# A change to a kernel

A Trainium2 kernel in raw Bass. Each change is traced through the code before it is run; then its result is given, and at the end why.

## The inputs

From the reference program:

~~~python
D_MODEL = 1024
BATCH = 1
SEQ = 256
DEPTH = 2
EPS = 1e-6
ROPE_THETA = 10000.0
N_BRANCH = 3
LRU_WIDTH = 512
LRU_BLOCKS = 8
LRU_BLOCK = LRU_WIDTH // LRU_BLOCKS
LRU_CONV = 4
LRU_C = 8.0
RET_HEADS = 8
RET_DK = 64
RET_DV = 64
RET_CHUNK = 128
MLA_HEADS = 8
MLA_Q_RANK = 384
MLA_KV_RANK = 256
MLA_NOPE = 64
MLA_ROPE = 32
MLA_V = 64
ATTN_BLOCK = 128
D_FF = 2816
FFN_CONV = 3
IN_SIZES = (LRU_WIDTH, LRU_WIDTH,
            RET_HEADS * RET_DK, RET_HEADS * RET_DK, RET_HEADS * RET_DV, RET_HEADS * RET_DV,
            MLA_Q_RANK, MLA_KV_RANK, MLA_ROPE,
            N_BRANCH * D_MODEL)
N_IN = (2 * LRU_WIDTH + 2 * RET_HEADS * RET_DK + 2 * RET_HEADS * RET_DV
        + MLA_Q_RANK + MLA_KV_RANK + MLA_ROPE + N_BRANCH * D_MODEL)
kernel_name = "hybrid_lru_retention_mla_convglu"
~~~

The reference program's inputs, by name, type and shape:

~~~text
x: float32 [1, 256, 1024]
c: float32 [1, 1024]
positions: int32 [1, 256]
ada_w: float32 [2, 1024, 6144]
ada_b: float32 [2, 6144]
mix_pre_g: float32 [2, 1024]
mix_post_g: float32 [2, 1024]
w_in: float32 [2, 1024, 6816]
lru_conv_w: float32 [2, 4, 512]
lru_conv_b: float32 [2, 512]
lru_wa: float32 [2, 8, 64, 64]
lru_ba: float32 [2, 512]
lru_wx: float32 [2, 8, 64, 64]
lru_bx: float32 [2, 512]
lru_lambda: float32 [2, 512]
lru_wo: float32 [2, 512, 1024]
ret_wo: float32 [2, 512, 1024]
mla_q_norm_g: float32 [2, 384]
mla_w_uq: float32 [2, 384, 768]
mla_kv_norm_g: float32 [2, 256]
mla_w_ukv: float32 [2, 256, 1024]
mla_wo: float32 [2, 512, 1024]
w_out: float32 [2, 1024, 1024]
ffn_pre_g: float32 [2, 1024]
ffn_post_g: float32 [2, 1024]
ffn_w_up: float32 [2, 1024, 5632]
ffn_conv_w: float32 [2, 3, 5632]
ffn_conv_b: float32 [2, 5632]
ffn_w_down: float32 [2, 2816, 1024]
~~~

## The kernel

This version passes the check below. Parts that the changes do not touch are left out, as marked.

~~~python
from contextlib import ExitStack
import numpy as np
import concourse.bass as bass
from concourse import mybir
P = 128
F32 = mybir.dt.float32
F32R = mybir.dt.float32r
I32 = mybir.dt.int32
ACT = mybir.ActivationFunctionType
ALU = mybir.AluOpType
AX_X = mybir.AxisListType.X
EPS = 1e-6
# ... lines 13 to 15 left out
HEADS = 8
TINY = 2.0 ** -115
# ... lines 18 to 21 left out
    def at(self, l, k):
        return l * self.n + k
def constants(seq):
    f = np.arange(P)
    ident = np.eye(P)
    same_head = (f[:, None] // 64 == f[None, :] // 64).astype(np.float64)
    center = ident - same_head / 64.0
    mean64 = same_head / 64.0
    ones = np.ones((P, P))
    def rotation(dim):
        half = dim // 2
        r = np.zeros((P, P))
        for m in range(P):
            if m % dim < half:
                r[m + half, m] = -1.0
            else:
                r[m - half, m] = 1.0
        return r
# ... lines 40 to 43 left out
    decay = [np.where(diff >= 0, np.exp(np.maximum(diff, 0) * g), 0.0) * 64 ** -0.5 for g in log_gamma]
    diag = np.where(np.arange(P)[None, :] <= np.arange(P)[:, None], 0.0, -1e30)
    mask = np.concatenate([diag, np.zeros((P, P)), diag], axis=1)
# ... lines 47 to 53 stand in the diff
    T = A["x"].shape[1]
    DK = D // P
    TC = T // P
    FF = A["ffn_w_down"].shape[1]
    NFF = FF // P
    W = A["lru_wo"].shape[1]
    WK = W // P
    QR = A["mla_w_uq"].shape[1]
    KVR = A["mla_w_ukv"].shape[1]
    QK, KVK = QR // P, KVR // P
    DQK = A["mla_w_uq"].shape[2] // HEADS
    NCONST = consts.shape[1]
    assert (D, T, FF, W, QR, KVR, DQK) == (1024, 256, 2816, 512, 384, 256, 96)
    SCALE = DQK ** -0.5
# ... lines 68 to 76 left out
    J = {}
    def block(name, src, k, cols):
        J[name] = len(mixer_blocks)
# ... lines 80 to 117 left out
        before = [b for b in range(j) if SLOT[b] == SLOT[j]]
        return before[-1] if before else max(b for b in range(NB) if SLOT[b] == SLOT[j]) - NB
    ctx = ExitStack()
    with ctx:
        def sb(name, shape, dt=F32):
            return ctx.enter_context(nc.sbuf_tensor(name, shape, dt))
        def sem(name):
            return ctx.enter_context(nc.semaphore(name))
        def sig(name, per_layer):
            return Sig(sem(name), per_layer)
        PS = ctx.enter_context(nc.psum_tensor("banks", [P, 8, 512], F32))
# ... lines 129 to 133 left out
        h32 = sb("h32", [P, DK, T])
# ... lines 135 to 139 left out
        grow = sb("grow", [P, D])
        cst = sb("cst", [P, NCONST])
        NPAR = 2 * P + 6 * DK
        cosr, sinr = sb("cosr", [P, T]), sb("sinr", [P, T])
# ... lines 144 to 146 left out
        mod = sb("mod", [P, 24])
        hscale = sb("hscale", [P, DK])
# ... lines 149 to 154 stand in the diff
        CD = sb("CD", [P, 8, T])
        EF = sb("EF", [P, 8, T])
        tmp = sb("tmp", [P, 5, T])
        lat = sb("lat", [P, 5, T])
        pbuf = sb("pbuf", [P, 2, 384])
        ptb = sb("ptb", [P, 2, 384])
        kr = sb("kr", [P, T])
        rot_tmp = pbuf[:].rearrange("p a b -> p (a b)")[:, 0:2 * T].rearrange("p (a b) -> p a b", a=2)
        rs2 = ptb[:, :, 0:T]
        decays = grow[:].rearrange("p (a b) -> p a b", b=T)
        oa_hi, oa_lo = sb("oa_hi", [P, 4, T], F32R), sb("oa_lo", [P, 4, T], F32R)
        ob_hi, ob_lo = sb("ob_hi", [P, 5, T], F32R), sb("ob_lo", [P, 5, T], F32R)
        wbd = sb("wbd", [P, 2, 4, P])
# ... lines 168 to 176 stand in the diff
        mask = piece(c0 + HEADS * T, 3 * P)
# ... lines 178 to 193 left out
        def pc(name, i=0, n=1):
            return cur[:, col[name] + i:col[name] + i + n]
# ... lines 196 to 208 left out
        ang_ready, trig_ready = sem("ang_ready"), sem("trig_ready")
# ... lines 210 to 215 left out
        tick, sp_tick = sem("pool_tick"), sem("sp_tick")
# ... lines 217 to 221 left out
        n_tp, n_ha, n_hd, n_hi, n_lo = sig("n_tp", 8), sig("n_ha", 4), sig("n_hd", 4), sig("n_hi", 4), sig("n_lo", 4)
# ... lines 223 to 244 stand in the diff
        kt_ps, kt_t, kt_c, kt_sum, kt = sig("kt_ps", 1), sig("kt_t", 1), sig("kt_c", 1), sig("kt_sum", 1), sig("kt", 2)
        qt_ps, qt_t, qt_c, qt = sig("qt_ps", 4), sig("qt_t", 4), sig("qt_c", 4), sig("qt", 4)
        s_ps, s_m, s_max, s_neg = sig("s_ps", 8), sig("s_m", 8), sig("s_max", 8), sig("s_neg", 8)
        s_e, s_rc, s_n, s_tp, s_tev, s_av = (sig(n, 8) for n in ("s_e", "s_rc", "s_n", "s_tp", "s_tev", "s_av"))
        m_ohi, m_olo = sig("m_ohi", 2), sig("m_olo", 2)
        my_ps, mg_ps = sig("my_ps", 6), sig("mg_ps", 6)
        mg_th, mg_y, m_acc = sig("mg_th", 12), sig("mg_y", 12), sig("m_acc", 12)
# ... lines 252 to 259 left out
            return raw_in[SLOT[j]]
# ... lines 261 to 267 stand in the diff
        def kv_parts(t, j, packed):
# ... lines 269 to 279 left out
        def _(sp):
# ... lines 281 to 291 left out
            with sp.Fori(0, L) as l:
                for j, (src, k, cols) in enumerate(mixer_blocks):
                    sp.wait_ge(lo_ready.s, lo_ready.at(l, RING + previous(j) + 1))
                    if j == 2:
                        sp.wait_ge(ada0_sum, 4)
# ... lines 297 to 304 stand in the diff
                                sp.dma_start(wbd[64 * b:64 * b + 64, m, :, 64 * b:64 * b + 64], blockw).then_inc(wbd_in.s, 16)
# ... lines 306 to 380 left out
        def _(act):
# ... lines 382 to 413 left out
            def split_block(l, j):
                if j == J[("c", 2)]:
                    r = block_shape(raw, j)
                    d = w_hi[:, SLOT[j], :].rearrange("p (k n) -> p k n", k=DK)
                    act.wait_ge(slot_in(j).s, slot_in(j).at(l, 16 * (NTH[j] + 1)))
                    act.wait_ge(blk_used.s, blk_used.at(l, RING + previous(j) + 1))
                    A_(d[:, :, 0:P], r[:, :, 0:P], ACT.Copy)
                    A_(d[:, :, P:2 * P].rearrange("p k (q n) -> p k q n", q=4),
                       r[:, :, P:P + 32].unsqueeze(2).to_broadcast([P, DK, 4, 32]), ACT.Copy).then_inc(hi_ready.s, 1)
                elif j == J[("ukv", 0)]:
                    act.wait_ge(slot_in(j).s, slot_in(j).at(l, 16 * (NTH[j] + 1)))
                    act.wait_ge(blk_used.s, blk_used.at(l, RING + previous(j) + 1))
                    for d, r in zip(kv_parts(w_hi, j, True), kv_parts(raw, j, False)):
                        a = A_(d, r, ACT.Copy)
                    a.then_inc(hi_ready.s, 1)
                elif j < NM:
                    split_hi(l, j, block_shape(w_hi, j), block_shape(raw, j))
                else:
                    split_hi(l, j, w_hi[:, SLOT[j], :], raw[:, SLOT[j], :])
# ... lines 433 to 484 left out
            def flat2(t, i):
                return t[:, 2 * i:2 * i + 2, :].rearrange("p a b -> p (a b)")
# ... lines 487 to 492 left out
            with act.Fori(0, L) as l:
                half_start(l, 0, 0)
                act.wait_ge(v_ps.s, v_ps.at(l, 1))
                A_(flat2(CD, 0), PS[:, 6, :], ACT.Copy).then_inc(v_ev.s, 1)
# ... lines 497 to 507 stand in the diff
                        a = A_(EF[:, t, :], PS[:, (3, 1)[i], T * (t % 2):T * (t % 2) + T], ACT.Identity,
                               scale=pc("lru_conv_w", 12 + t), bias=pc("lru_conv_b", t))
                    a.then_inc(lx_c0.s, 1)
                    split_block(l, 9 + i)
                def lru_gates(i):
                    for n in (2 * i, 2 * i + 1):
                        act.wait_ge(lr_ps.s, lr_ps.at(l, n + 1))
                        for b in range(2):
                            t = 2 * (n % 2) + b
# ... lines 517 to 534 stand in the diff
                lru_gates(1)
                act.wait_ge(lr_ev.s, lr_ev.at(l, 1))
                for t in range(4):
                    a = A_(decays[:, t, :], h32[:, 4 + t, :], ACT.Exp, scale=pc("-8sp", t))
                a.then_inc(l_at.s, 1)
# ... lines 540 to 558 stand in the diff
                def ret_out(i):
                    act.wait_ge(rs_av.s, rs_av.at(l, 4 * i + 4))
                    act.wait_ge(cs_ps.s, cs_ps.at(l, 1))
# ... lines 562 to 579 left out
                for i in range(2):
                    act.wait_ge(ry_ps.s, ry_ps.at(l, i + 1))
                    A_(flat2(lat, i), PS[:, (5, 0)[i], :], ACT.Square).then_inc(rv_sq.s, 1)
                q_out(2)
                q_out(3)
# ... lines 585 to 591 stand in the diff
                        dst = CD[0:64, 4 * i + b:4 * i + b + 3:2, :]
# ... lines 593 to 605 stand in the diff
                    act.wait_ge(r_o.s, r_o.at(l, i + 1))
                    A_(flat2(oa_hi, i), flat2(tmp, i), ACT.Copy).then_inc(r_ohi.s, 1)
# ... lines 608 to 612 left out
                def gate(m):
# ... lines 614 to 619 left out
                    A_(flat2(lat, m % 2), PS[:, gate_bank(m), :], ACT.Tanh, scale=0.5).then_inc(mg_th.s, 1)
# ... lines 621 to 629 stand in the diff
                        act.wait_ge(s_av.s, s_av.at(l, h - 1))
                    A_(ptb[:, h % 2, :], PS[:, 1, 0:384], ACT.Copy).then_inc(s_tev.s, 1)
# ... lines 632 to 643 left out
                for m in range(12):
# ... lines 645 to 652 left out
                    if m % 2 == 0:
# ... lines 654 to 659 stand in the diff
# ... lines 660 to 715 left out
        def _(dve):
# ... lines 717 to 784 left out
            def split_block(l, j):
                if j == J[("c", 2)]:
                    r = block_shape(raw, j)
                    h = w_hi[:, SLOT[j], :].bitcast(F32).rearrange("p (k n) -> p k n", k=DK)
                    d = w_lo[:, SLOT[j], :].rearrange("p (k n) -> p k n", k=DK)
                    dve.wait_ge(hi_ready.s, hi_ready.at(l, j + 1))
                    V.tensor_tensor(d[:, :, 0:P], r[:, :, 0:P], h[:, :, 0:P], ALU.subtract)
                    V.tensor_tensor(d[:, :, P:2 * P].rearrange("p k (q n) -> p k q n", q=4),
                                    r[:, :, P:P + 32].unsqueeze(2).to_broadcast([P, DK, 4, 32]),
                                    h[:, :, P:2 * P].rearrange("p k (q n) -> p k q n", q=4),
                                    ALU.subtract).then_inc(lo_ready.s, 1)
                elif j == J[("ukv", 0)]:
                    dve.wait_ge(hi_ready.s, hi_ready.at(l, j + 1))
                    for d, r, h in zip(kv_parts(w_lo, j, True), kv_parts(raw, j, False), kv_parts(w_hi, j, "read")):
                        v = V.tensor_tensor(d, r, h, ALU.subtract)
                    v.then_inc(lo_ready.s, 1)
                elif j < NM:
                    _, k, cols = mixer_blocks[j]
                    n = k * cols
                    s = SLOT[j]
                    split_lo(l, j, w_lo[:, s, 0:n], raw[:, s, 0:n], w_hi[:, s, 0:n].bitcast(F32))
                else:
                    s = SLOT[j]
                    split_lo(l, j, w_lo[:, s, :], raw[:, s, :], w_hi[:, s, :].bitcast(F32))
# ... lines 809 to 882 left out
            def flat2(t, i):
# ... lines 884 to 889 stand in the diff
# ... lines 890 to 893 left out
# ... lines 894 to 916 stand in the diff
# ... lines 917 to 920 left out
                def lru_taps(i):
                    dve.wait_ge(lx_c0.s, lx_c0.at(l, i + 1))
                    for tap in range(3):
                        d = 3 - tap
                        for b in range(2):
# ... lines 926 to 928 left out
                            V.scalar_tensor_tensor(EF[:, t, d:T], PS[:, (3, 1)[i], T * b:T * b + T - d],
                                                   pc("lru_conv_w", 4 * tap + t), EF[:, t, d:T], ALU.mult,
# ... lines 931 to 975 stand in the diff
# ... lines 976 to 994 left out
                def rotary_q(i):
                    dve.wait_ge(qt_ps.s, qt_ps.at(l, i + 1))
                    two = rot_tmp[RR]
                    q2 = AB[RR, 2 * i:2 * i + 2, :]
# ... lines 999 to 1029 stand in the diff
                    b = (3, 5)[h % 2]
                    pb = pbuf[:, h % 2, :]
                    m = mx[:, h % 2, :]
# ... lines 1033 to 1052 stand in the diff
                    if m % 2 == 0:
# ... lines 1054 to 1071 left out
                for m in range(12):
# ... lines 1073 to 1075 left out
                    if m in (5, 8):
                        i = m // 4 - 1
                        dve.wait_ge(m_ohi.s, m_ohi.at(l, i + 1))
                        V.tensor_tensor(flat2(oa_lo, i), PS[:, 2, :], flat2(oa_hi, i).bitcast(F32), ALU.subtract).then_inc(m_olo.s, 1)
                    if m % 2 == 0 and m > 0:
                        split_block(l, j + RING)
# ... lines 1082 to 1093 stand in the diff
                        dve.wait_ge(l_ohi.s, l_ohi.at(l, 1))
                        V.tensor_tensor(ob_lo[:, 0:4, :], EF[:, 4:8, :], ob_hi[:, 0:4, :].bitcast(F32),
                                        ALU.subtract).then_inc(l_olo.s, 1)
# ... lines 1097 to 1155 left out
        def _(pe):
            MM = nc.tensor.matmul
            def mm3(ps, w_pair, a_pair, first, last, weights_move=False):
                (wh, wl), (ah, al) = w_pair, a_pair
                for n, (w, a) in enumerate(((wh, al), (wl, ah), (wh, ah))):
                    lhs, rhs = (a, w) if weights_move else (w, a)
                    ins = MM(ps, lhs, rhs, start=first and n == 0, stop=last and n == 2)
                return ins
# ... lines 1164 to 1194 left out
            def flat2(t, i):
                return t[:, 2 * i:2 * i + 2, :].rearrange("p a b -> p (a b)")
# ... lines 1197 to 1217 left out
            def two_tiles(l, j, bank):
                ready(l, j)
                if j == J[("c", 2)]:
                    wh, wl = (t[:, SLOT[j], :].rearrange("p (k n) -> p k n", k=DK) for t in (w_hi, w_lo))
                else:
                    wh, wl = weights(j)
                for b in range(2):
                    for k in range(DK):
                        ins = mm3(PS[:, bank, T * b:T * b + T],
                                  (wh[:, k, P * b:P * b + P], wl[:, k, P * b:P * b + P]), h_pair(k), k == 0, k == DK - 1)
                ins.then_inc(blk_used.s, 1)
            pe.wait_ge(par_ready, 3 * L)
            to_features(0, 0, 0)
            with pe.Fori(0, L) as l:
                ada_n = l * 2 * GROUPS
                pe.wait_ge(mod_ready.s, mod_ready.at(l, 1))
                for c in range(TC):
                    pe.wait_ge(n_lo.s, n_lo.at(l, c + 1))
                    for i in range(2):
# ... lines 1237 to 1248 left out
                        elif i == 1:
                            ins.then_inc(v_ps.s, 1)
                for i in range(4):
# ... lines 1252 to 1271 stand in the diff
                        t = 2 * (i % 2) + b
                        ins = MM(PS[:, (5, 0, 3, 1)[i], T * b:T * b + T], wbd[:, i // 2, t, :], EF[:, t, :], start=True, stop=True)
# ... lines 1274 to 1279 stand in the diff
                lru_gate(2)
# ... lines 1281 to 1290 left out
                def ret_av(h):
# ... lines 1292 to 1294 left out
                    pb = pbuf[:, h % 2, :]
# ... lines 1296 to 1322 stand in the diff
                ret_av(2)
# ... lines 1324 to 1330 stand in the diff
                ret_score(6)
                ret_score(7)
                def uq(i):
# ... lines 1334 to 1336 left out
                    for pair in range(2):
# ... lines 1338 to 1340 left out
                        for b in range(2):
                            cols = slice(DQK * (2 * pair + b), DQK * (2 * pair + b) + DQK)
                            for k in range(QK):
# ... lines 1344 to 1350 stand in the diff
                pe.wait_ge(rs_p.s, rs_p.at(l, 8))
# ... lines 1352 to 1359 left out
                def uk(i):
                    pe.wait_ge(uq_ev.s, uq_ev.at(l, i + 2))
                    for b in range(2):
                        t = 2 * i + b
                        for k in range(KVK):
# ... lines 1365 to 1387 stand in the diff
                    if h >= 2:
                        pe.wait_ge(s_m.s, s_m.at(l, h - 1))
# ... lines 1390 to 1420 left out
                    return ins
# ... lines 1422 to 1428 stand in the diff
                        for k in range(DK):
                            ins = mm3(PS[:, gate_bank(m), T * t:T * t + T],
                                      (wh[:, k, P * t:P * t + P], wl[:, k, P * t:P * t + P]), h_pair(k), k == 0, k == DK - 1)
                    ins.then_inc(blk_used.s if m % 2 == 0 else mg_ps.s, 1)
                def merge_product(m):
# ... lines 1434 to 1440 left out
                        merge_y(b, i, wj).then_inc(my_ps.s, 1)
# ... lines 1442 to 1458 stand in the diff
                pe.wait_ge(uk_ev.s, uk_ev.at(l, 2))
                pe.wait_ge(uv_ev.s, uv_ev.at(l, 2))
# ... lines 1461 to 1597 left out
~~~

## The check

Each version is built for the chip and then run in the instruction-level simulator with its race detector on. The run must end, and the outputs must be finite and agree with the reference within bounds. A version can fail by a data race, a semaphore race, a deadlock, NaN or inf, wrong values, a read of memory that it has not written, or a refusal by the build. The simulator fills memory that was never written with NaN and refuses most reads of bytes that still belong to an earlier tile.

## Change 1, to the kernel above

~~~diff
--- before.py
+++ after.py
@@ -47,7 +47,9 @@
     inv_ret = (ROPE_THETA ** (-np.arange(0, 64, 2) / 64.0))[f % 32][:, None]
     inv_mla = (ROPE_THETA ** (-np.arange(0, 32, 2) / 32.0))[f % 16][:, None]
     eps = np.full((P, 1), EPS)
-    parts = [ident, ones, inv_ret, inv_mla, eps, center, mean64, rotation(64), rotation(32), *decay, mask]
+    q_eps = np.full((P, 1), EPS * 96)
+    tiny = np.full((P, 1), TINY)
+    parts = [ident, ones, inv_ret, inv_mla, eps, q_eps, tiny, center, mean64, rotation(64), rotation(32), *decay, mask]
     return np.concatenate(parts, axis=1).astype(np.float32)
 def trunk_kernel(nc, A, consts, out):
     L, D, N_ADA = A["ada_w"].shape
@@ -149,6 +151,8 @@
         gcol = sb("gcol", [P, DK])
         cact = sb("cact", [P, DK])
         st = sb("st", [P, 16])
+        lat_sd, lat_rc = sb("lat_sd", [P, 4]), sb("lat_rc", [P, 4])
+        var_sd, var_rc = sb("var_sd", [P, 2, 8]), sb("var_rc", [P, 2, 8])
         mx = sb("mx", [P, 2, 8])
         spt = sb("spt", [P, 8, 2 * WK])
         AB = sb("AB", [P, 8, T])
@@ -168,9 +172,9 @@
         pos_i = kr[:].bitcast(I32)
         def piece(i, n=P):
             return cst[:, i:i + n]
-        NFIRST = 2 * P + 3
+        NFIRST = 2 * P + 5
         ident, ones = piece(0), piece(P)
-        inv_ret, inv_mla, eps = (piece(2 * P + i, 1) for i in range(3))
+        inv_ret, inv_mla, eps, q_eps, tiny = (piece(2 * P + i, 1) for i in range(5))
         center, mean64, rot_r, rot_m = (piece(NFIRST + P * i) for i in range(4))
         c0 = NFIRST + 4 * P
         decay = cst[:, c0:c0 + HEADS * T].rearrange("p (h t) -> p h t", h=HEADS)
@@ -223,22 +227,23 @@
         grow_ps, grow_ev = sig("grow_ps", 4), sig("grow_ev", 4)
         y_ps = sig("y_ps", 2)
         p_ss, p_sq, p_rs, p_y = (sig(n, 4) for n in ("p_ss", "p_sq", "p_rs", "p_y"))
-        wbd_in, wbd_zero = sig("wbd_in", 64), sig("wbd_zero", 1)
-        v_ps, qk_ev, v_ev = sig("v_ps", 1), sig("qk_ev", 4), sig("v_ev", 2)
+        wbd_in = sig("wbd_in", 64)
+        v_ps, v_ev = sig("v_ps", 1), sig("v_ev", 2)
         g_th, g_ev = sig("g_th", 2), sig("g_ev", 2)
         rot_ps, rot_t, rot_c, rope = sig("rot_ps", 4), sig("rot_t", 4), sig("rot_c", 4), sig("rope", 4)
         rs_ps, rs_p, rs_av = sig("rs_ps", 8), sig("rs_p", 8), sig("rs_av", 8)
         ry_ev, ry_ps = sig("ry_ev", 2), sig("ry_ps", 2)
-        rv_sq, rv_ps, rv_sd, rv_rc = sig("rv_sq", 2), sig("rv_ps", 2), sig("rv_sd", 2), sig("rv_rc", 2)
+        rv_sq, rv_ps, rv_sd, rv_rc, rv_x, rv_bc = (sig(n, 2) for n in ("rv_sq", "rv_ps", "rv_sd", "rv_rc", "rv_x", "rv_bc"))
         r_yn, r_o, r_ohi, r_olo = sig("r_yn", 2), sig("r_o", 2), sig("r_ohi", 2), sig("r_olo", 2)
         lx_c0, lx_c, lg_ev = sig("lx_c0", 2), sig("lx_c", 12), sig("lg_ev", 2)
         lr_ps, lr_ev = sig("lr_ps", 4), sig("lr_ev", 2)
-        l_at, l_aa, l_v = sig("l_at", 2), sig("l_aa", 1), sig("l_v", 2)
+        l_at, l_aa, l_v = sig("l_at", 2), sig("l_aa", 1), sig("l_v", 1)
         l_mult, l_ix, l_u, l_h, l_o = sig("l_mult", 1), sig("l_ix", 1), sig("l_u", 1), sig("l_h", 4), sig("l_o", 1)
         l_ohi, l_olo = sig("l_ohi", 1), sig("l_olo", 1)
-        c_ev, kr_ev, c_sq = sig("c_ev", 3), sig("kr_ev", 1), sig("c_sq", 3)
-        cs_ps, cs_sd, cs_rc = sig("cs_ps", 1), sig("cs_sd", 1), sig("cs_rc", 1)
-        cn, cn_hi, cn_lo = sig("cn", 2), sig("cn_hi", 1), sig("cn_lo", 1)
+        kr_ev, c_sq = sig("kr_ev", 1), sig("c_sq", 3)
+        cq_hi, cq_lo, ckv_ev = sig("cq_hi", 2), sig("cq_lo", 2), sig("ckv_ev", 2)
+        cs_ps, cs_sd, cs_rc, cs_bc = (sig(n, 1) for n in ("cs_ps", "cs_sd", "cs_rc", "cs_bc"))
+        cn, cn_hi, cn_lo = sig("cn", 1), sig("cn_hi", 1), sig("cn_lo", 1)
         uq_ps, uq_ev = sig("uq_ps", 2), sig("uq_ev", 4)
         uk_ps, uk_ev = sig("uk_ps", 2), sig("uk_ev", 2)
         uv_ps, uv_ev = sig("uv_ps", 1), sig("uv_ev", 2)
@@ -261,7 +266,7 @@
         def product_done(eng, l, j):
             eng.wait_ge(blk_used.s, blk_used.at(l, RING + j + 1))
         def gate_bank(m):
-            return 5 if m == 1 else (4, 6)[m % 2]
+            return (3, 5)[m] if m < 2 else (4, 6)[m % 2]
         def block_shape(t, j):
             _, k, cols = mixer_blocks[j]
             return t[:, SLOT[j], 0:k * cols].rearrange("p (k n) -> p k n", k=k)
@@ -297,8 +302,6 @@
                     sp.sem_inc(sp_tick, 1)
                     sp.dma_start(block_shape(raw, j), src(l)).then_inc(slot_in(j).s, 16)
                     if j == 4:
-                        sp.wait_ge(wbd_zero.s, wbd_zero.at(l, 1))
-                        sp.sem_inc(sp_tick, 1)
                         for m, name in enumerate(("lru_wa", "lru_wx")):
                             for b in range(2):
                                 blockw = A[name][bass.ds(l, 1)].rearrange("a (i b) h k -> (a b) h i k", b=2)[b]
@@ -497,11 +500,8 @@
                 split_block(l, 3)
                 product_done(act, l, J[("v", 1)])
                 A_(flat2(CD, 1), PS[:, 3, :], ACT.Copy).then_inc(v_ev.s, 1)
-                for i in range(4):
-                    product_done(act, l, J[("q", 0)] + i)
-                    A_(flat2(AB, i), PS[:, (2, 4, 5, 0)[i], :], ACT.Copy).then_inc(qk_ev.s, 1)
-                    for j in ((4, 5), (), (6, 7), (8,))[i]:
-                        split_block(l, j)
+                for j in range(4, 9):
+                    split_block(l, j)
                 for i in range(2):
                     product_done(act, l, J[("lx", i)])
                     for t in (2 * i, 2 * i + 1):
@@ -517,18 +517,23 @@
                             a = A_(h32[:, (4 if i == 0 else 0) + t, :], PS[:, (5, 0, 3, 1)[n], T * b:T * b + T], ACT.Sigmoid,
                                    bias=pc("lru_ba" if i == 0 else "lru_bx", t))
                     a.then_inc(lr_ev.s, 1)
-                act.wait_ge(rope.s, rope.at(l, 4))
+                def gained(dst, src, name, i):
+                    return A_(dst, src, ACT.Copy, scale=pc(name, i))
                 product_done(act, l, J[("c", 0)])
-                A_(flat2(lat, 0), PS[:, 4, :], ACT.Copy).then_inc(c_ev.s, 1)
+                for i in range(2):
+                    a = gained(ob_hi[:, i, :], PS[:, 4, T * i:T * i + T], "mla_q_norm_g", i)
+                a.then_inc(cq_hi.s, 1)
+                act.wait_ge(rot_ps.s, rot_ps.at(l, 4))
                 A_(flat2(tmp, 0), PS[:, 4, :], ACT.Square).then_inc(c_sq.s, 1)
                 split_block(l, 11)
                 product_done(act, l, J[("c", 1)])
-                A_(flat2(lat, 1), PS[:, 6, :], ACT.Copy).then_inc(c_ev.s, 1)
+                gained(ob_hi[:, 2, :], PS[:, 6, 0:T], "mla_q_norm_g", 2).then_inc(cq_hi.s, 1)
+                gained(lat[:, 3, :], PS[:, 6, T:2 * T], "mla_kv_norm_g", 0).then_inc(ckv_ev.s, 1)
                 A_(flat2(tmp, 1), PS[:, 6, :], ACT.Square).then_inc(c_sq.s, 1)
                 split_block(l, 12)
                 lru_gates(0)
                 product_done(act, l, J[("c", 2)])
-                A_(lat[:, 4, :], PS[:, 2, 0:T], ACT.Copy).then_inc(c_ev.s, 1)
+                gained(lat[:, 4, :], PS[:, 2, 0:T], "mla_kv_norm_g", 1).then_inc(ckv_ev.s, 1)
                 A_(tmp[:, 4, :], PS[:, 2, 0:T], ACT.Square).then_inc(c_sq.s, 1)
                 A_(kr[:], PS[:, 2, T:2 * T], ACT.Copy).then_inc(kr_ev.s, 1)
                 split_block(l, 13)
@@ -540,19 +545,21 @@
                 for t in range(4):
                     a = A_(h32[:, 4 + t, :], h32[:, 4 + t, :], ACT.Tanh, scale=pc("8sp", t))
                 a.then_inc(l_at.s, 1)
+                act.wait_ge(l_ix.s, l_ix.at(l, 1))
+                A_(EF[:, 0:4, :], decays, ACT.Square).then_inc(l_aa.s, 1)
                 product_done(act, l, J[("g", 0)])
-                A_(flat2(CD, 2), PS[:, 6, :], ACT.Tanh, scale=0.5).then_inc(g_th.s, 1)
+                A_(flat2(CD, 2), PS[:, 4, :], ACT.Tanh, scale=0.5).then_inc(g_th.s, 1)
                 split_block(l, 14)
                 act.wait_ge(cs_ps.s, cs_ps.at(l, 1))
-                A_(rs2[:, 0, :], PS[:, 4, 0:T], ACT.Sqrt, scale=1.0 / QR, bias=eps)
-                A_(rs2[:, 1, :], PS[:, 4, T:2 * T], ACT.Sqrt, scale=1.0 / KVR, bias=eps).then_inc(cs_sd.s, 1)
-                act.wait_ge(l_v.s, l_v.at(l, 2))
-                A_(h32[:, 4:8, :], h32[:, 4:8, :], ACT.Sqrt).then_inc(l_mult.s, 1)
+                A_(lat_sd[:, 0:2], PS[:, 6, 0:2], ACT.Sqrt, scale=1.0 / (QR * SCALE ** 2), bias=q_eps)
+                A_(lat_sd[:, 2:4], PS[:, 6, 2:4], ACT.Sqrt, scale=1.0 / KVR, bias=eps).then_inc(cs_sd.s, 1)
+                act.wait_ge(l_v.s, l_v.at(l, 1))
+                A_(h32[:, 4:8, :], h32[:, 4:8, :], ACT.Sqrt, bias=tiny).then_inc(l_mult.s, 1)
                 product_done(act, l, J[("g", 1)])
                 A_(flat2(CD, 3), PS[:, 2, :], ACT.Tanh, scale=0.5).then_inc(g_th.s, 1)
                 split_block(l, 15)
-                act.wait_ge(cn.s, cn.at(l, 2))
-                A_(ob_hi[:], lat[:], ACT.Copy).then_inc(cn_hi.s, 1)
+                act.wait_ge(cn.s, cn.at(l, 1))
+                A_(ob_hi[:, 3:5, :], lat[:, 3:5, :], ACT.Copy).then_inc(cn_hi.s, 1)
                 product_done(act, l, J[("lg", 0)])
                 A_(flat2(EF, 2), PS[:, 4, :], ACT.Gelu_apprx_tanh).then_inc(lg_ev.s, 1)
                 split_block(l, 16)
@@ -585,7 +592,7 @@
                 split_block(l, 19)
                 for i in range(2):
                     act.wait_ge(rv_ps.s, rv_ps.at(l, i + 1))
-                    A_(flat2(lat, i), PS[:, (1, 2)[i], :], ACT.Sqrt, bias=eps).then_inc(rv_sd.s, 1)
+                    A_(var_sd[:, i, :], PS[:, (1, 2)[i], 0:8], ACT.Sqrt, bias=eps).then_inc(rv_sd.s, 1)
                 def k_out(i):
                     act.wait_ge(uk_ps.s, uk_ps.at(l, i + 1))
                     for b in range(2):
@@ -593,13 +600,17 @@
                         a = A_(dst, PS[64 * b:64 * b + 64, (4, 6)[i], :].rearrange("p (a b) -> p a b", a=2), ACT.Copy)
                     a.then_inc(uk_ev.s, 1)
                 k_out(0)
+                for i in range(2):
+                    act.wait_ge(rv_rc.s, rv_rc.at(l, i + 1))
+                    A_(flat2(lat, i).rearrange("p (a b) -> p a b", b=64), var_rc[:, i, :].unsqueeze(2).to_broadcast([P, 8, 64]),
+                       ACT.Copy).then_inc(rv_x.s, 1)
                 act.wait_ge(l_o.s, l_o.at(l, 1))
                 for c in range(TC):
                     if c == 0:
                         act.wait_ge(uv_ps.s, uv_ps.at(l, 1))
                     else:
                         product_done(act, l, J[("ukv", 0)])
-                    A_(flat2(EF, c), PS[:, (3, 1)[c], :], ACT.Copy).then_inc(uv_ev.s, 1)
+                    A_(flat2(EF, c), PS[:, (3, 4)[c], :], ACT.Copy).then_inc(uv_ev.s, 1)
                 split_block(l, 20)
                 A_(ob_hi[:, 0:4, :], EF[:, 4:8, :], ACT.Copy).then_inc(l_ohi.s, 1)
                 for i in range(2):
@@ -621,9 +632,15 @@
                 def softmax_exp(h):
                     act.wait_ge(s_neg.s, s_neg.at(l, h + 1))
                     pb = pbuf[:, h % 2, :]
-                    A_(pb[:, 0:P], pb[:, 0:P], ACT.Exp, bias=mx[:, h % 2, 2:3], accum_out=mx[:, h % 2, 4:5])
-                    A_(pb[:, P:3 * P], pb[:, P:3 * P], ACT.Exp, bias=mx[:, h % 2, 3:4],
+                    A_(pb[:, 0:P], pb[:, 0:P], ACT.Exp, scale=lat_rc[:, 0:1], bias=mx[:, h % 2, 2:3],
+                       accum_out=mx[:, h % 2, 4:5])
+                    A_(pb[:, P:3 * P], pb[:, P:3 * P], ACT.Exp, scale=lat_rc[:, 1:2], bias=mx[:, h % 2, 3:4],
                        accum_out=mx[:, h % 2, 5:6]).then_inc(s_e.s, 1)
+                def softmax_norm(h):
+                    act.wait_ge(s_rc.s, s_rc.at(l, h + 1))
+                    pb = pbuf[:, h % 2, :]
+                    A_(pb[:, 0:P], pb[:, 0:P], ACT.Copy, scale=mx[:, h % 2, 6:7])
+                    A_(pb[:, P:3 * P], pb[:, P:3 * P], ACT.Copy, scale=mx[:, h % 2, 7:8]).then_inc(s_n.s, 1)
                 def transposed(h):
                     act.wait_ge(s_tp.s, s_tp.at(l, h + 1))
                     if h >= 2:
@@ -654,6 +671,9 @@
                         split_block(l, j + RING)
                     else:
                         split_block(l, j + RING + 1)
+                    if m < HEADS:
+                        softmax_norm(m)
+                    if m % 2 == 1:
                         split_block(l, j + RING + 2)
                     if m == 9:
                         gate_rows(l, 0, 0, 3)
@@ -884,6 +904,7 @@
                 return t[:, 2 * i:2 * i + 2, :].rearrange("p a b -> p (a b)")
             def twice(t):
                 return t[:].unsqueeze(1).to_broadcast([P, 2, T])
+            V.memset(wbd[:], 0.0).then_inc(ang_ready, 1)
             dve.wait_ge(trig_ready, 4)
             dve.wait_ge(ada0_done, 4)
             this_layer(0)
@@ -894,23 +915,31 @@
             split_block(0, 0)
             with dve.Fori(0, L) as l:
                 half_start(l, 0, 0)
-                V.memset(wbd[:], 0.0).then_inc(wbd_zero.s, 1)
-                def rope_pair(i):
+                def rope_bank(i):
+                    return PS[:, (2, 4, 5, 0)[i], :].rearrange("p (a b) -> p a b", a=2)
+                def rope_parts(i):
+                    product_done(dve, l, J[("q", 0)] + i)
+                    if i >= 2:
+                        dve.wait_ge(rot_ps.s, rot_ps.at(l, i - 1))
+                    two = tmp[:, 2 * (i % 2):2 * (i % 2) + 2, :]
+                    V.tensor_tensor(AB[:, 2 * i:2 * i + 2, :], rope_bank(i), twice(cosr), ALU.mult).then_inc(rot_c.s, 1)
+                    V.tensor_tensor(two, rope_bank(i), twice(sinr), ALU.mult).then_inc(rot_t.s, 1)
+                def rope_sum(i):
                     dve.wait_ge(rot_ps.s, rot_ps.at(l, i + 1))
-                    two = tmp[:, 2 * (i % 2):2 * (i % 2) + 2, :]
-                    ps = PS[:, (6, 2, 5, 0)[i], :].rearrange("p (a b) -> p a b", a=2)
-                    V.tensor_tensor(two, ps, twice(sinr), ALU.mult).then_inc(rot_t.s, 1)
-                    V.tensor_tensor(AB[:, 2 * i:2 * i + 2, :], AB[:, 2 * i:2 * i + 2, :], twice(cosr), ALU.mult).then_inc(rot_c.s, 1)
-                    dve.wait_ge(rot_t.s, rot_t.at(l, i + 1))
                     dve.wait_ge(rot_c.s, rot_c.at(l, i + 1))
-                    V.tensor_tensor(AB[:, 2 * i:2 * i + 2, :], AB[:, 2 * i:2 * i + 2, :], two, ALU.add).then_inc(rope.s, 1)
-                for j in range(3, 8):
-                    split_block(l, j)
-                rope_pair(0)
-                rope_pair(1)
+                    V.tensor_tensor(AB[:, 2 * i:2 * i + 2, :], AB[:, 2 * i:2 * i + 2, :], rope_bank(i), ALU.add).then_inc(rope.s, 1)
+                split_block(l, 3)
+                split_block(l, 4)
+                rope_parts(0)
+                split_block(l, 5)
+                rope_parts(1)
+                split_block(l, 6)
+                split_block(l, 7)
+                rope_parts(2)
+                rope_sum(0)
+                rope_parts(3)
+                rope_sum(1)
                 split_block(l, 8)
-                rope_pair(2)
-                rope_pair(3)
                 def ret_scores(h):
                     dve.wait_ge(rs_ps.s, rs_ps.at(l, h + 1))
                     if h >= 2:
@@ -931,45 +960,52 @@
                                                    ALU.add).then_inc(lx_c.s, 1)
                 def silu(i):
                     dve.wait_ge(g_th.s, g_th.at(l, i + 1))
-                    V.scalar_tensor_tensor(flat2(CD, 2 + i), flat2(CD, 2 + i), 1.0, PS[:, (6, 2)[i], :], ALU.add,
+                    V.scalar_tensor_tensor(flat2(CD, 2 + i), flat2(CD, 2 + i), 1.0, PS[:, (4, 2)[i], :], ALU.add,
                                            ALU.mult).then_inc(g_ev.s, 1)
+                def latent_low(i):
+                    dve.wait_ge(cq_hi.s, cq_hi.at(l, 1 + i // 2))
+                    dve.wait_ge(c_sq.s, c_sq.at(l, 1 + i // 2))
+                    v = V.scalar_tensor_tensor(ob_lo[:, i, :], PS[:, (4, 4, 6)[i], T * (i % 2):T * (i % 2) + T], pc("mla_q_norm_g", i),
+                                               ob_hi[:, i, :].bitcast(F32), ALU.mult, ALU.subtract)
+                    if i > 0:
+                        v.then_inc(cq_lo.s, 1)
                 lru_taps(0)
+                rope_sum(2)
                 split_block(l, 9)
+                rope_sum(3)
                 lru_taps(1)
-                for j in range(10, 14):
-                    split_block(l, j)
+                split_block(l, 10)
+                latent_low(0)
+                latent_low(1)
+                split_block(l, 11)
+                latent_low(2)
+                split_block(l, 12)
+                split_block(l, 13)
+                dve.wait_ge(lr_ev.s, lr_ev.at(l, 2))
+                V.tensor_tensor(h32[:, 0:4, :], h32[:, 0:4, :], EF[:, 0:4, :], ALU.mult).then_inc(l_ix.s, 1)
                 ret_scores(0)
                 ret_scores(1)
-                dve.wait_ge(lr_ev.s, lr_ev.at(l, 2))
-                V.tensor_tensor(h32[:, 0:4, :], h32[:, 0:4, :], EF[:, 0:4, :], ALU.mult).then_inc(l_ix.s, 1)
-                dve.wait_ge(l_ix.s, l_ix.at(l, 1))
+                silu(0)
+                split_block(l, 14)
+                dve.wait_ge(cs_sd.s, cs_sd.at(l, 1))
+                V.reciprocal(lat_rc[:], lat_sd[:]).then_inc(cs_rc.s, 1)
                 dve.wait_ge(l_at.s, l_at.at(l, 2))
-                V.tensor_tensor(EF[:, 0:4, :], decays, decays, ALU.mult).then_inc(l_aa.s, 1)
                 dve.wait_ge(l_aa.s, l_aa.at(l, 1))
                 V.scalar_tensor_tensor(h32[:, 4:8, :], EF[:, 0:4, :], 1.0, h32[:, 4:8, :], ALU.add, ALU.mult).then_inc(l_v.s, 1)
-                dve.wait_ge(l_v.s, l_v.at(l, 1))
-                V.tensor_scalar(h32[:, 4:8, :], h32[:, 4:8, :], TINY, None, ALU.max).then_inc(l_v.s, 1)
-                silu(0)
-                split_block(l, 14)
                 ret_scores(2)
                 ret_scores(3)
                 gate_column(l, 0)
-                dve.wait_ge(cs_sd.s, cs_sd.at(l, 1))
-                V.reciprocal(rs2, rs2).then_inc(cs_rc.s, 1)
-                dve.wait_ge(cs_rc.s, cs_rc.at(l, 1))
-                dve.wait_ge(c_ev.s, c_ev.at(l, 3))
-                for i in range(5):
-                    gain = pc("mla_q_norm_g", i) if i < QK else pc("mla_kv_norm_g", i - QK)
-                    v = V.scalar_tensor_tensor(lat[:, i, :], lat[:, i, :], gain, rs2[:, 0 if i < QK else 1], ALU.mult, ALU.mult)
-                    if i in (2, 4):
-                        v.then_inc(cn.s, 1)
+                dve.wait_ge(cs_bc.s, cs_bc.at(l, 1))
+                dve.wait_ge(ckv_ev.s, ckv_ev.at(l, 2))
+                V.tensor_tensor(lat[:, 3:5, :], lat[:, 3:5, :], PS[:, 6, 0:T].unsqueeze(1).to_broadcast([P, 2, T]),
+                                ALU.mult).then_inc(cn.s, 1)
                 silu(1)
                 split_block(l, 15)
                 ret_scores(4)
                 ret_scores(5)
                 dve.wait_ge(cn_hi.s, cn_hi.at(l, 1))
-                dve.wait_ge(cn.s, cn.at(l, 2))
-                V.tensor_tensor(ob_lo[:], lat[:], ob_hi[:].bitcast(F32), ALU.subtract).then_inc(cn_lo.s, 1)
+                dve.wait_ge(cn.s, cn.at(l, 1))
+                V.tensor_tensor(ob_lo[:, 3:5, :], lat[:, 3:5, :], ob_hi[:, 3:5, :].bitcast(F32), ALU.subtract).then_inc(cn_lo.s, 1)
                 split_block(l, 16)
                 dve.wait_ge(l_mult.s, l_mult.at(l, 1))
                 V.tensor_tensor(h32[:, 0:4, :], h32[:, 0:4, :], h32[:, 4:8, :], ALU.mult).then_inc(l_u.s, 1)
@@ -999,31 +1035,34 @@
                     c2, s2 = (t[RR, :].unsqueeze(1).to_broadcast([32, 2, T]) for t in (cosm, sinm))
                     if i > 0:
                         dve.wait_ge(qt.s, qt.at(l, i))
-                    V.tensor_tensor(two, PS[RR, (3, 1, 2, 3)[i], :].rearrange("p (a b) -> p a b", a=2), s2, ALU.mult).then_inc(qt_t.s, 1)
+                    V.tensor_tensor(two, PS[RR, (1, 4, 3, 1)[i], :].rearrange("p (a b) -> p a b", a=2), s2, ALU.mult).then_inc(qt_t.s, 1)
                     V.tensor_tensor(q2, q2, c2, ALU.mult).then_inc(qt_c.s, 1)
                     dve.wait_ge(qt_t.s, qt_t.at(l, i + 1))
                     dve.wait_ge(qt_c.s, qt_c.at(l, i + 1))
                     V.tensor_tensor(q2, q2, two, ALU.add).then_inc(qt.s, 1)
+                def variance(i):
+                    dve.wait_ge(rv_sd.s, rv_sd.at(l, i + 1))
+                    V.reciprocal(var_rc[:, i, :], var_sd[:, i, :]).then_inc(rv_rc.s, 1)
                 def group_norm(i):
-                    dve.wait_ge(rv_sd.s, rv_sd.at(l, i + 1))
-                    V.reciprocal(flat2(lat, i), flat2(lat, i)).then_inc(rv_rc.s, 1)
-                    dve.wait_ge(rv_rc.s, rv_rc.at(l, i + 1))
-                    V.scalar_tensor_tensor(flat2(tmp, i), PS[:, (5, 0)[i], :], 0.5, flat2(lat, i), ALU.mult,
-                                           ALU.mult).then_inc(r_yn.s, 1)
+                    dve.wait_ge(rv_bc.s, rv_bc.at(l, i + 1))
+                    dve.wait_ge(g_ev.s, g_ev.at(l, i + 1))
+                    V.tensor_tensor(flat2(tmp, i), flat2(CD, 2 + i), PS[:, (1, 2)[i], :], ALU.mult).then_inc(r_yn.s, 1)
                     dve.wait_ge(r_yn.s, r_yn.at(l, i + 1))
-                    dve.wait_ge(g_ev.s, g_ev.at(l, i + 1))
-                    V.tensor_tensor(flat2(tmp, i), flat2(tmp, i), flat2(CD, 2 + i), ALU.mult).then_inc(r_o.s, 1)
+                    V.scalar_tensor_tensor(flat2(tmp, i), PS[:, (5, 0)[i], :], 0.5, flat2(tmp, i), ALU.mult,
+                                           ALU.mult).then_inc(r_o.s, 1)
                 def ret_low(i):
                     dve.wait_ge(r_ohi.s, r_ohi.at(l, i + 1))
                     V.tensor_tensor(flat2(oa_lo, i), flat2(tmp, i), flat2(oa_hi, i).bitcast(F32), ALU.subtract).then_inc(r_olo.s, 1)
+                variance(0)
+                variance(1)
                 group_norm(0)
+                group_norm(1)
+                split_block(l, 20)
+                ret_low(0)
+                ret_low(1)
                 rotary_key()
                 rotary_q(0)
                 rotary_q(1)
-                split_block(l, 20)
-                group_norm(1)
-                ret_low(0)
-                ret_low(1)
                 rotary_q(2)
                 rotary_q(3)
                 def softmax_scores(h):
@@ -1033,20 +1072,16 @@
                     dve.wait_ge(s_ps.s, s_ps.at(l, h + 1))
                     if h >= 2:
                         dve.wait_ge(s_tp.s, s_tp.at(l, h - 1))
-                    V.scalar_tensor_tensor(pb, PS[:, b, 0:384], SCALE, mask, ALU.mult, ALU.add).then_inc(s_m.s, 1)
+                    V.tensor_tensor(pb, PS[:, b, 0:384], mask, ALU.add).then_inc(s_m.s, 1)
                     dve.wait_ge(s_m.s, s_m.at(l, h + 1))
                     V.tensor_reduce(m[:, 0:1], pb[:, 0:P], AX_X, ALU.max)
                     V.tensor_reduce(m[:, 1:2], pb[:, P:3 * P], AX_X, ALU.max).then_inc(s_max.s, 1)
                     dve.wait_ge(s_max.s, s_max.at(l, h + 1))
-                    V.tensor_scalar(m[:, 2:4], m[:, 0:2], -1.0, None, ALU.mult).then_inc(s_neg.s, 1)
-                def softmax_norm(h):
-                    pb = pbuf[:, h % 2, :]
+                    V.scalar_tensor_tensor(m[:, 2:4], m[:, 0:2], -1.0, lat_rc[:, 0:2], ALU.mult, ALU.mult).then_inc(s_neg.s, 1)
+                def softmax_sum(h):
                     m = mx[:, h % 2, :]
                     dve.wait_ge(s_e.s, s_e.at(l, h + 1))
                     V.reciprocal(m[:, 6:8], m[:, 4:6]).then_inc(s_rc.s, 1)
-                    dve.wait_ge(s_rc.s, s_rc.at(l, h + 1))
-                    V.tensor_scalar(pb[:, 0:P], pb[:, 0:P], m[:, 6:7], None, ALU.mult)
-                    V.tensor_scalar(pb[:, P:3 * P], pb[:, P:3 * P], m[:, 7:8], None, ALU.mult).then_inc(s_n.s, 1)
                 def merge(m):
                     b, i = m // 4, m % 4
                     y = PS[:, 0, :]
@@ -1082,12 +1117,12 @@
                     merge(m)
                     if m == 0:
                         softmax_scores(0)
-                        softmax_norm(0)
+                        softmax_sum(0)
                         split_block(l, j + RING)
+                    if 0 < m < HEADS:
+                        softmax_sum(m)
                     if m % 2 == 1:
                         split_block(l, j + RING + 1)
-                    if 0 < m < HEADS:
-                        softmax_norm(m)
                     if m % 2 == 1:
                         split_block(l, j + RING + 2)
                     if m == 1:
@@ -1252,20 +1287,21 @@
                     two_tiles(l, J[("q", 0)] + i, (2, 4, 5, 0)[i])
                 ada_part(ada_n, 0)
                 def rotate(i):
-                    pe.wait_ge(qk_ev.s, qk_ev.at(l, i + 1))
                     if i == 0:
                         pe.wait_ge(tables_in, 16)
                         pe.wait_ge(v_ev.s, v_ev.at(l, 2))
-                    MM(PS[:, (6, 2, 5, 0)[i], :], rot_r, flat2(AB, i), start=True, stop=True).then_inc(rot_ps.s, 1)
+                    pe.wait_ge(rot_c.s, rot_c.at(l, i + 1))
+                    pe.wait_ge(rot_t.s, rot_t.at(l, i + 1))
+                    MM(PS[:, (2, 4, 5, 0)[i], :], rot_r, flat2(tmp, i % 2), start=True, stop=True).then_inc(rot_ps.s, 1)
                 rotate(0)
                 rotate(1)
                 two_tiles(l, J[("lx", 0)], 3)
                 rotate(2)
+                two_tiles(l, J[("lx", 1)], 1)
                 rotate(3)
-                two_tiles(l, J[("lx", 1)], 1)
                 ada_part(ada_n, 1)
+                pe.wait_ge(rope.s, rope.at(l, 2))
                 two_tiles(l, J[("c", 0)], 4)
-                pe.wait_ge(rot_t.s, rot_t.at(l, 4))
                 two_tiles(l, J[("c", 1)], 6)
                 def lru_gate(i):
                     for b in range(2):
@@ -1274,6 +1310,7 @@
                     ins.then_inc(lr_ps.s, 1)
                 pe.wait_ge(wbd_in.s, wbd_in.at(l, 64))
                 pe.wait_ge(lx_c.s, lx_c.at(l, 12))
+                pe.wait_ge(rope.s, rope.at(l, 4))
                 lru_gate(0)
                 lru_gate(1)
                 two_tiles(l, J[("c", 2)], 2)
@@ -1296,27 +1333,34 @@
                     v = CD[:, 0:4, :].rearrange("p (c a) b -> p c (a b)", c=2)
                     MM(y, v[:, 0, 64 * h:64 * h + 64], pb[:, 0:T], start=True, stop=False)
                     MM(y[:, P:T], v[:, 1, 64 * h:64 * h + 64], pb[:, T:T + P], start=False, stop=True).then_inc(rs_av.s, 1)
-                pe.wait_ge(c_ev.s, c_ev.at(l, 2))
-                pe.wait_ge(c_sq.s, c_sq.at(l, 2))
-                two_tiles(l, J[("g", 0)], 6)
-                pe.wait_ge(rope.s, rope.at(l, 4))
+                pe.wait_ge(c_sq.s, c_sq.at(l, 1))
+                pe.wait_ge(cq_lo.s, cq_lo.at(l, 1))
+                two_tiles(l, J[("g", 0)], 4)
                 pe.wait_ge(lr_ev.s, lr_ev.at(l, 1))
                 ret_score(0)
                 ret_score(1)
                 pe.wait_ge(c_sq.s, c_sq.at(l, 3))
-                for i in range(5):
-                    part = 0 if i < QK else 1
-                    ins = MM(PS[:, 4, T * part:T * part + T], ones, tmp[:, i, :], start=i in (0, QK), stop=i in (QK - 1, 4))
+                pe.wait_ge(cq_lo.s, cq_lo.at(l, 2))
+                for part, chunks in enumerate((range(QK), range(QK, 5))):
+                    for c in range(TC):
+                        for i in chunks:
+                            ins = MM(PS[:, 6, TC * part + c:TC * part + c + 1], tmp[:, i, P * c:P * c + P], ones[:, 0:1],
+                                     start=i == chunks[0], stop=i == chunks[-1])
                 ins.then_inc(cs_ps.s, 1)
                 pe.wait_ge(kr_ev.s, kr_ev.at(l, 1))
                 two_tiles(l, J[("g", 1)], 2)
+                pe.wait_ge(cs_rc.s, cs_rc.at(l, 1))
+                for c in range(TC):
+                    ins = MM(PS[:, 6, P * c:P * c + P], lat_rc[:, TC + c:TC + c + 1].to_broadcast([P, P]), ident,
+                             start=True, stop=True)
+                ins.then_inc(cs_bc.s, 1)
                 ada_part(ada_n, 3)
                 pe.wait_ge(lr_ev.s, lr_ev.at(l, 2))
                 ret_av(0)
                 ret_av(1)
                 ret_score(2)
                 ret_score(3)
-                pe.wait_ge(cs_sd.s, cs_sd.at(l, 1))
+                pe.wait_ge(g_ev.s, g_ev.at(l, 1))
                 two_tiles(l, J[("lg", 0)], 4)
                 pe.wait_ge(gcol_ready.s, gcol_ready.at(l, 1))
                 ada_part(ada_n, 4)
@@ -1324,7 +1368,7 @@
                 ret_av(3)
                 ret_score(4)
                 ret_score(5)
-                pe.wait_ge(g_ev.s, g_ev.at(l, 1))
+                pe.wait_ge(cn.s, cn.at(l, 1))
                 two_tiles(l, J[("lg", 1)], 6)
                 ret_av(4)
                 ret_av(5)
@@ -1344,7 +1388,6 @@
                                 ins = mm3(PS[0:DQK, (2, 4, 6, 3)[n], T * b:T * b + T], (wh[:, k, cols], wl[:, k, cols]),
                                           (ob_hi[:, k, :], ob_lo[:, k, :]), k == 0, k == QK - 1)
                         ins.then_inc(uq_ps.s if pair == 0 else blk_used.s, 1)
-                pe.wait_ge(cn_lo.s, cn_lo.at(l, 1))
                 uq(0)
                 ret_av(6)
                 ret_av(7)
@@ -1365,23 +1408,38 @@
                             ins = mm3(PS[:, (4, 6)[i], T * b:T * b + T], (wh[:, k, 0, P * t:P * t + P], wl[:, k, 0, P * t:P * t + P]),
                                       (ob_hi[:, QK + k, :], ob_lo[:, QK + k, :]), k == 0, k == KVK - 1)
                     ins.then_inc(uk_ps.s, 1)
+                def head_means(i):
+                    pe.wait_ge(rv_sq.s, rv_sq.at(l, i + 1))
+                    for t in range(2):
+                        for c in range(TC):
+                            n = 2 * (2 * t + c)
+                            ins = MM(PS[:, (1, 2)[i], n:n + 2], lat[:, 2 * i + t, P * c:P * c + P], mean64[:, 0:P:64],
+                                     start=True, stop=True)
+                    ins.then_inc(rv_ps.s, 1)
+                def head_scales(i):
+                    pe.wait_ge(rv_x.s, rv_x.at(l, i + 1))
+                    wide = flat2(lat, i)
+                    for n in range(2 * TC):
+                        ins = nc.tensor.transpose(PS[:, (1, 2)[i], P * n:P * n + P], wide[:, P * n:P * n + P], ident)
+                    ins.then_inc(rv_bc.s, 1)
+                pe.wait_ge(cn_lo.s, cn_lo.at(l, 1))
                 uk(0)
-                pe.wait_ge(rv_sq.s, rv_sq.at(l, 1))
-                MM(PS[:, 1, :], mean64, flat2(lat, 0), start=True, stop=True).then_inc(rv_ps.s, 1)
+                head_means(0)
                 uk(1)
-                pe.wait_ge(rv_sq.s, rv_sq.at(l, 2))
-                MM(PS[:, 2, :], mean64, flat2(lat, 1), start=True, stop=True).then_inc(rv_ps.s, 1)
+                head_means(1)
                 for c in range(TC):
-                    sg, cnt = ((uq_ev, 4), (rv_sd, 1))[c]
+                    sg, cnt = ((uq_ev, 4), (uk_ev, 1))[c]
                     pe.wait_ge(sg.s, sg.at(l, cnt))
                     for k in range(KVK):
                         cs = slice(P * c, P * c + P)
-                        ins = mm3(PS[:, (3, 1)[c], :], (wh[:, k, 1, :], wl[:, k, 1, :]),
+                        ins = mm3(PS[:, (3, 4)[c], :], (wh[:, k, 1, :], wl[:, k, 1, :]),
                                   (ob_hi[:, QK + k, cs], ob_lo[:, QK + k, cs]), k == 0, k == KVK - 1, weights_move=True)
                     ins.then_inc(uv_ps.s if c == 0 else blk_used.s, 1)
+                    head_scales(c)
                 ada_part(ada_n, 5)
-                pe.wait_ge(rv_sd.s, rv_sd.at(l, 2))
-                MM(PS[:, 2, 0:T], rot_m, kr[:], start=True, stop=True).then_inc(kt_ps.s, 1)
+                def key_rotate():
+                    pe.wait_ge(r_yn.s, r_yn.at(l, 2))
+                    MM(PS[:, 2, 0:T], rot_m, kr[:], start=True, stop=True).then_inc(kt_ps.s, 1)
                 def mla_score(h):
                     bank = (3, 5)[h % 2]
                     q, k = AB[0:DQK, h, :], CD[0:DQK, h, :]
@@ -1422,7 +1480,7 @@
                 def merge_gate(m):
                     gj = J[("gate", m // 4, m % 4)]
                     ready(l, gj)
-                    sg, n = ((uk_ev, 1), (r_yn, 1), (mg_th, 1), (uk_ev, 2))[m] if m < 4 else (mg_th, m - 1)
+                    sg, n = ((uv_ev, 1), (r_o, 1), (qt_t, 2), (uk_ev, 2))[m] if m < 4 else (mg_th, m - 1)
                     pe.wait_ge(sg.s, sg.at(l, n))
                     wh, wl = weights(gj)
                     for t in range(2):
@@ -1442,17 +1500,17 @@
                     else:
                         merge_y(b, i, wj).then_inc(blk_used.s, 2)
                 def q_rotate(i):
-                    sg, n = ((uv_ev, 1), (uv_ev, 2), (kt_t, 1), (qt_t, 1))[i]
+                    sg, n = ((r_yn, 1), (uv_ev, 2), (mg_th, 1), (qt_t, 1))[i]
                     pe.wait_ge(sg.s, sg.at(l, n))
-                    MM(PS[0:DQK, (3, 1, 2, 3)[i], :], rot_m[0:DQK, 0:DQK],
+                    MM(PS[0:DQK, (1, 4, 3, 1)[i], :], rot_m[0:DQK, 0:DQK],
                        AB[0:DQK, 2 * i:2 * i + 2, :].rearrange("p a b -> p (a b)"), start=True, stop=True).then_inc(qt_ps.s, 1)
+                merge_gate(0)
+                key_rotate()
                 q_rotate(0)
                 q_rotate(1)
-                merge_gate(0)
+                merge_gate(1)
                 q_rotate(2)
                 q_rotate(3)
-                merge_gate(1)
-                pe.wait_ge(r_yn.s, r_yn.at(l, 2))
                 merge_product(0)
                 pe.wait_ge(qt.s, qt.at(l, 4))
                 pe.wait_ge(kt.s, kt.at(l, 2))
~~~

### Trace

**Step 1. Inventory.**
- Constants: `q_eps`, `tiny`; `NFIRST` becomes 2P+5.
- New tiles `lat_sd`, `lat_rc`, `var_sd`, `var_rc`, 40 floats per partition in all.
- Semaphores: `wbd_zero`, `qk_ev`, `c_ev` go; `cq_hi`, `cq_lo`, `ckv_ev`, `cs_bc`, `rv_x`, `rv_bc` come; `l_v` and `cn` drop to 1.
- `gate_bank` gives 3, 5 for m = 0, 1.
- SP: the wait before the `wbd` DMA goes. DVE: one `wbd` memset before the loop, incrementing `ang_ready`.
- ACT: q/k copies removed; gained latents written to `ob_hi` and `lat`; `EF[:, 0:4]` = Square of `decays`; g0 in bank 4; small Sqrts; `rv_x` expansion; bank 4 for v; softmax scales and norm.
- DVE: rope from PSUM, `latent_low`, a reordered LRU part, `variance`, a changed group norm and softmax.
- PE: rotate in place in banks 2, 4, 5, 0; `cs` columns and broadcast in bank 6; head means and scales in banks 1 and 2; new orders and waits.

**Step 2. Constants.** Five one-column pieces sit at 2P+0..4, matching `parts`. The query scale is 1/sqrt(ss·96/384 + 96·EPS), which is SCALE/sqrt(ms+EPS). The values agree.

**Step 3. `wbd` zero against the DMA.** Can the DMA land before the memset? ACT runs `split_block(l, 11)` after c0 (block 8), so RING is 3. For j = 4, whose slot block 2 used last, SP waits `lo_ready.at(0, 3 + 2 + 1)` = 6: presets 3 plus splits 0, 1 and 2. Split 0 follows the memset on DVE, so the wait orders it. In layer 1 the PE reads of `wbd` reach DVE through `lr_ps` and `lr_ev`, then SP through `lo_ready`. The waiters on `ang_ready` are left out; the increment stands directly before the `trig_ready` wait.

**Step 4. Rope.** `rope_parts(0)` reads bank 2, writing `AB` (`rot_c` 1) and `tmp[0:2]` (`rot_t` 1). `rotate(0)` waits for both, then overwrites bank 2. `rope_parts(2)` reuses `tmp[0:2]` after `rot_ps` 1; `rope_parts(3)` waits `rot_ps` 2. `rope_sum(i)` waits `rot_ps` i+1 and its own `rot_c` i+1, closing the read of `AB`. Sine is equal on both halves of a rotation pair, so rotating x·sin gives the same value.
Next bank uses: bank 4 by c0 after `rope` 2; banks 5, 0 and 2 after `rope` 4. Bank 6 was v0, released by `v_ev` 2.

**Step 5. Deadlock over this order.** PE needs split 5 for q3, parts 0 and 1 for the rotates, split 6 for lx0, parts 2, split 7 for lx1, parts 3. DVE issues split 5, parts 1, splits 6 and 7, parts 2, sum 0, parts 3. ACT splits 4..8 need only blocks 1..5 used. No cycle: `rope_parts(3)` needs only `rotate(1)`.

**Step 6. Latents.** ACT writes `ob_hi[0:2]` (`cq_hi` 1), waits `rot_ps` 4, squares into `tmp[0:2]` (`c_sq` 1). `latent_low(0)` and `(1)` wait 1 and 1, so DVE and ACT do not read bank 4 together; `latent_low(2)` waits 2 and 2. `cq_lo` gets 1 at i = 1 and 2 at i = 2. g0 takes bank 4 after `c_sq` 1 and `cq_lo` 1; the `cs` columns take bank 6 after `c_sq` 3 and `cq_lo` 2. The columns accumulate one group after another, so the bank-wide bit clear of each start harms nothing.

**Step 7. Broadcast.** `cs_sd` 1, then `reciprocal`, `cs_rc` 1, then PE writes bank 6 with out[m, n] = rc[n]. `cn` waits `cs_bc` 1 and `ckv_ev` 2. lg1 takes bank 6 after `cn` 1; lg0 takes bank 4 after `g_ev` 1. These close.

**Step 8. The LRU part on ACT.** The printed order is:
- `act.wait_ge(lr_ev.s, lr_ev.at(l, 1))`
- four `A_(decays[:, t, :], h32[:, 4 + t, :], ACT.Exp, ...)`, then `a.then_inc(l_at.s, 1)`
- four Tanh on `h32[:, 4 + t, :]`, then `l_at` again
- `act.wait_ge(l_ix.s, l_ix.at(l, 1))`
- `A_(EF[:, 0:4, :], decays, ACT.Square).then_inc(l_aa.s, 1)`

Writing `EF[0:4]` is ordered: DVE's read of it increments `l_ix`, and PE's gate reads are behind `lr_ps`. What orders the read of `decays` after the Exp writes? Formerly DVE did the squaring behind `dve.wait_ge(l_at.s, l_at.at(l, 2))`. That wait now stands after the Square, before `l_v`, on DVE.

**Step 9. Could `l_ix` carry that order?** DVE increments `l_ix` after `dve.wait_ge(lr_ev.s, lr_ev.at(l, 2))`. ACT signals `lr_ev` 2 at the end of `lru_gates(1)`, before the first Exp. So `l_ix` 1 can be reached with `decays` still being written. Nothing else on ACT between the Exps and the Square is a wait. Lines 540 onward stand in the diff, so no hidden wait lies there.

Is ACT's own queue order enough? The Trainium skill's VectorE page says a same-engine read-after-write is not made safe by queue order, and reports a stale ScalarE accumulator output used by the next operation. The strict FIFO is issue order. It also reports that one intervening DVE operation removes the staleness on silicon; here four Tanhs intervene, but that is a timing observation and no semaphore. The kernel itself waits on `lr_ev` 1 from ACT before ACT reads the `h32[4:8]` that ACT's Sigmoids wrote, with all of `lru_gates(1)` between. The corresponding self-wait on `l_at` is absent. The pair, writes to `decays` then a read of `decays`, is unordered.

**Step 10. Other same-engine reads.** ACT softmax norm reads `pb` after `s_rc`, which DVE raises after `s_e`: ordered. The expansion reads `var_rc` after `rv_rc`. The Sqrt into `h32[4:8]` follows DVE's `l_v`. DVE's `r_yn`, `s_max` and `s_m` self-waits are kept. Only `decays` stands open.

**Step 11. Group norm and banks.** `head_means` writes bank 1 columns n = 0, 2, 4, 6 and 1, 3, 5, 7: token rows, two heads each. The expansion is 8×64 = 512 and the transposes return [feature, token] in columns P·n. ACT overwrites `lat` after `rv_ps` through `rv_sd`. `q_rotate(0)` takes bank 1 after `r_yn` 1; key rotation takes bank 2 after `r_yn` 2; gate 0 takes bank 3 after `uv_ev` 1; gate 1 takes bank 5 after `r_o` 1; `q_rotate(1)` takes bank 4 after `uv_ev` 2; `q_rotate(2)` takes bank 3 after `mg_th` 1; gate 2 takes bank 4 after `qt_t` 2. Each matches the last reader.

**Step 12. Softmax.** The mask is added before the positive per-row scale; bias = −max·rc matches scale rc, and both `lat_rc` columns match their query chunk. The last `lat_rc` reads by ACT precede the next layer's reciprocal through `s_e`.

**Step 13. Weighing.** Banks, counts, values and queue orders hold where printed. The open place is the ACT Square of `decays` with no wait on `l_at`, present on every schedule and in every layer. The expected first failure is the race detector reporting a read-after-write on `decays` (the `grow` buffer). The remaining chance is that the detector takes ACT's own order as enough.

Verdict before the run: it fails with a data race (chance of passing: 14 in 100).

### Result

The version failed with a data race.

~~~text
RaceCondition: Single-core race (core 0)
READ(grow) without proper synchronization with prior op WRITE(grow) which is Activation instruction #77, but this READ is only synchronized with Activation instructions through #76.
Prior Instruction I-1352 : ACT Activation wait:S[lr_ev]>=R[Activation_tmp_1349] out=[dt.float32@grow_set:[[1024, 128], [1, 256]]] in=[dt.float32@h32_set+1024:[[2048, 128], [1, 256]], 0, dt.float32@cur_set+248:[[304, 128], [1, 1]], 0] func=ActivationFunctionType.Exp 
Current Instruction I-1361 : ACT Activation wait:S[l_ix]>=R[Activation_tmp_1232] out=[dt.float32@EF_set:[[2048, 128], [1, 1024]]] in=[dt.float32@grow_set:[[1024, 128], [1, 1024]], 0, 1, 0] func=ActivationFunctionType.Square  update:S[l_aa]++1
~~~

## Trying a fix

Steps 8 and 9 found it: the first Exp into `grow`, Activation #77, and the Square in I-1361. The wait on `l_ix` reaches Activation only through #76, the last work before the Exps. The Square needs ACT's own wait on the first `l_at`, which the fourth Exp raises.

~~~diff
--- before.py
+++ after.py
@@ -547,4 +547,5 @@
                 a.then_inc(l_at.s, 1)
                 act.wait_ge(l_ix.s, l_ix.at(l, 1))
+                act.wait_ge(l_at.s, l_at.at(l, 1))
                 A_(EF[:, 0:4, :], decays, ACT.Square).then_inc(l_aa.s, 1)
                 product_done(act, l, J[("g", 0)])
~~~

Count 1 of `l_at` comes from the last Exp, so all four writes of `decays` precede the Square. The Tanh increment that the wait does not count follows the counted one on ACT, as the second `lr_ev` does in the passing kernel. Both increments are issued before the wait, so no cycle arises. The remaining risk is a second fault further on, in the reordered banks or in left-out lines such as the waiters on `ang_ready`; the printed orders show none. Chance of passing: 80 in 100.

The patched version passed the check.

The pass confirms that the missing order was the first count of `l_at`; the patched version was not run on a chip. The patch cures the fault and adds no more order than the four Exps need, since it does not wait for the Tanhs' count. The squaring stays on ACT and no part of the change is given up. The wait could equally stand just before the one on `l_ix`. The waiters on `ang_ready`, which the forecast left open, are not printed.

## Why change 1 failed

A wait orders a read only after the work that precedes the increment it counts, and the race message shows that the detector does not take ACT's own queue order in place of such a wait. In the passing kernel DVE squared `decays` behind `dve.wait_ge(l_at.s, l_at.at(l, 2))`. The Trainium skill's VectorE page says that a same-engine read-after-write can be stale, but that one intervening DVE operation removed it. Here four Tanhs intervene on ScalarE, so harm on a chip is unclear.

The trace in hindsight. Steps 8 and 9 decided it and hold. The result settles the doubt left in step 13, whether the detector takes ACT's own order as enough: it does not. The patched version passes with this one wait added, so step 10's "Only `decays` stands open" holds in the simulator. Step 3 rested on left-out lines for the ring size, the preset counts and the waiters on `ang_ready`.

To carry over. When an operation moves to the engine that produces its input, check that the consumer's wait on that producer's semaphore moves with it, and trace whether the increment that any replacement wait counts comes only after the producing writes rather than before them.
